# A change to a kernel

A Trainium2 kernel in raw Bass. Each change is traced through the code before it is run; then its result is given, and at the end why.

## The inputs

From the reference program:

~~~python
D_MODEL = 1024
BATCH = 1
SEQ = 256
DEPTH = 2
DN_HEAD_DIM = 128
DN_HEADS = D_MODEL // (2 * DN_HEAD_DIM)
DN_WIDTH = DN_HEADS * DN_HEAD_DIM
DN_CONV = 5
DN_CHUNK = 64
HG_EXPAND = 128
HG_HEAD_DIM = 128
HG_HEADS = D_MODEL // (2 * HG_HEAD_DIM)
HG_KEY_WIDTH = HG_HEADS * HG_EXPAND
HG_VAL_WIDTH = HG_HEADS * HG_HEAD_DIM
HG_CHUNK = 32
D_FF = 2816
FFN_CONV = 3
EPS = 1e-6
IN_SIZES = (3 * DN_WIDTH, DN_WIDTH, 2 * DN_HEADS, 2 * DN_HEADS,
            HG_KEY_WIDTH, HG_KEY_WIDTH, HG_KEY_WIDTH, HG_VAL_WIDTH, HG_VAL_WIDTH,
            D_MODEL, D_MODEL)
IN_COLS = 4 * DN_WIDTH + 4 * DN_HEADS + 3 * HG_KEY_WIDTH + 2 * HG_VAL_WIDTH + 2 * D_MODEL
HEAD_DIM = 64
N_HEADS = D_MODEL // HEAD_DIM
A_KV_HEADS = 4
CMP_BLOCK = 32
CMP_STRIDE = 16
CMP_HIDDEN = 256
SEL_BLOCK = 64
N_SELECT = 16
WINDOW_A = 512
QUERY_BLOCK = 128
B_KV_HEADS = 2
WINDOW_B = 128
N_A_LAYERS = max(1, DEPTH // 2)
CONV_WIDTH = 3
ROPE_THETA = 10000.0
NEG = -1e30
FORCE = 1e6
def setup_inputs(seed=0):
    out = dict(first_inputs(seed))
    for name, value in second_inputs(seed + 1).items():
        if name != "x":
            out[name + "_2"] = value
    return out
def setup_inputs(seed=0):
    import zlib
    import numpy as np
    out = dict(_drawn_inputs(seed))
    spreads = {}
    factors = {'dn_norm': 4.406,
     'hg_norm': 4.816,
     'ffn_conv_bias': 3.147,
     'norm_attn_2': 6.011,
     'norm_ffn_2': 2.77,
     'kv_norm_2': 8.0,
     'b_sinks_2': 9.368,
     'ffn_conv_b_2': 2.82,
     'final_norm_2': 8.061}
    for name, (base, spread) in spreads.items():
        noise = np.random.default_rng([zlib.crc32(name.encode()), seed]).standard_normal(out[name].shape)
        drawn = base * np.exp(spread * noise) if base else spread * noise
        out[name] = jnp.asarray(drawn.astype(out[name].dtype))
    for name, factor in factors.items():
        out[name] = (out[name] * factor).astype(out[name].dtype)
    return out
~~~

## The kernel

This version passes the check below. Parts that the changes do not touch are left out, as marked.

~~~python
import numpy as np
from contextlib import ExitStack
import concourse.bass as bass
from concourse import mybir
F = mybir.dt.float32
R = mybir.dt.float32r
U8 = mybir.dt.uint8
ALU = mybir.AluOpType
ACT = mybir.ActivationFunctionType
AX = mybir.AxisListType.X
NEG = -1e30
EPS = 1e-6
# ... lines 13 to 37 left out
    def up(self, *key, of=None):
        self.n += self.by
        if key:
            self.value[key] = self.n
        if of is not None:
            of.append((self.h, self.n))
        return self.h, self.by
# ... lines 45 to 52 left out
        self.bank, self.former, self.emptied = {}, {}, {}
# ... lines 54 to 58 left out
        self.bank[key], self.former[key] = i, former
        return self.tiles[i]
    def give(self, *key):
        self.free.append((self.bank[key], key))
    def before(self, *key):
        return self.emptied.get(self.former[key], [])
    def out(self, *key):
        return self.emptied.setdefault(key, []) if self.dry else []
# ... lines 67 to 71 left out
    def wait_ge(self, h, v):
        if v > self.seen.get(id(h), 0):
            self.seen[id(h)] = v
            self.e.wait_ge(h, v)
# ... lines 76 to 88 left out
def program(nc, a):
    P_AT, P_W = par_layout()
    ctx = ExitStack()
    with ctx:
# ... lines 93 to 106 left out
        MK = sb("MK", 21 * 128, U8)
# ... lines 108 to 112 left out
        with nc.sbuf_tensor("SB", [128, 13312], F) as SB:
# ... lines 114 to 122 left out
        ps = Banks([ctx.enter_context(nc.psum_tensor(f"PS{i}", [128, 512], F)) for i in range(8)])
        P, A, V, G = (line(f"s_{name}_done") for name in ("pe_group", "act", "dve", "pool"))
# ... lines 125 to 138 left out
        onesrow = ONES[:, 0:1].to_broadcast([128, 256])
# ... lines 140 to 144 left out
        rs2 = rs.unsqueeze(1).to_broadcast([128, 2, 256])
# ... lines 146 to 197 left out
        z_after = [max(i for i in range(b + 16) if slot[i] == NRAW - 1) for b in MIXERS]
        def raw(i):
            return RAW[:, slot[i] * 2048:slot[i] * 2048 + plan[i][1]]
        def half(W, i):
            s = (i % NWS) * 2048
            return W[:, s:s + plan[i][1]]
        def slot_before(i):
            return i - NWS if i >= NWS else None
        q_, k_, vt = SA[:, 0:1024], SA[:, 1024:2048], SA[:, 2048:3072]
        it, hq = SA[:, 3072:4096], SA[:, 4096:5120]
        bb = SA[:, 5120:5120 + 8 * 258].rearrange("p (c t) -> p c t", c=8)
        bk = SA[:, 7184:9232]
        vf = SA[:, 9232:10256]
        qkv = [SA[:, 0:512], SA[:, 512:1024], SA[:, 1024:1536], SA[:, 1536:2048],
               SA[:, 9232:9744], SA[:, 9744:10256]]
        ZR = [SA[:, 9232:10256], SA[:, 0:1024], SA[:, 10256:11280], SA[:, 1024:2048]]
        AT6 = SB[:, 0:3072].rearrange("p (b h n) -> p b h n", b=6, h=4)
        QKT = SB[:, 3072:6144]
        XI, XT = SB[:, 6144:8192], SB[:, 8192:10240]
        YBs = [SB[:, 10240:10752], SB[:, 10752:11264]]
# ... lines 218 to 223 stand in the diff
        AR = [SB[:, 1024:1536], SB[:, 1536:2048]]
        TP = [SB[:, 2048:2560], SB[:, 2560:3072]]
        abT = SB[0:16, 2048:2304]
        sg = SM[:, 40:256]
        lb_, bg, g_, gc = (v3(sg[:, 16 * j:16 * j + 16], 2) for j in range(4))
        gw1, gw2, nea = v3(sg[:, 64:96], 2), v3(sg[:, 96:128], 2), sg[:, 128:136]
        gB = XT.rearrange("p (j c n) -> p j c n", j=2, c=8)
        HT = [[SB[:, 6144 + 512 * m:6656 + 512 * m] for m in range(3)],
              [SB[:, 7680:8192], SB[:, 10240:10752], SB[:, 10752:11264]]]
        Dm = [att[:, 384 * n:384 * n + 384] for n in range(4)]
        QKv = QKT.rearrange("p (d h n) -> p d h n", d=2, h=4)
        MKv = MK[:, :].rearrange("p (k l n) -> p k l n", k=3, l=7)
        XIv, XTv = (x.rearrange("p (d m n) -> p d m n", d=2, m=8) for x in (XIc, XTc))
        YBv = [y.rearrange("p (m n) -> p m n", m=8) for y in YBs]
        attv = att.rearrange("p (h s t) -> p h s t", h=4, s=2)
        HGI = [(kind, lv) for lv in (7, 0, 1, 2, 3, 4, 5, 6) for kind in range(2)]
        TM = [y.rearrange("p (h n) -> p h n", h=4) for y in YBs]
        attc = SB[:, 7168:7680].rearrange("p (m n) -> p m n", m=8)
        attq = att.rearrange("p (h q t) -> p h q t", h=4, q=4)
        vtv = vt.rearrange("p (j h n) -> p j h n", j=2, h=4)
        itv = it.rearrange("p (j h n) -> p j h n", j=2, h=4)
        O, rr, sqo = XI, XT, att
        zg = RAW[:, 2048 * (NRAW - 1):2048 * NRAW]
        gt = [SA[:, o:o + 512] for o in (4096, 4608, 5120, 9728, 10240, 10752)] + [SB[:, 0:512], SB[:, 512:1024]]
        MG = [SB[:, 4096:4608], SB[:, 4608:5120]]
        def at_d(d, j):
            return AT6[:, 4 - (2 * d + j)]
        def at_c(d):
            return AT6[:, 5 if d == 0 else 0]
# ... lines 253 to 260 stand in the diff
            return p.rearrange("p (m n) -> p m n", m=8)
        def own_square(b, of):
            return attq[HALF[b], :, 0:4:3, HALF[of]]
        def heads(x):
            return x.rearrange("p (h s) n -> p h s n", h=4)
        def corner(x, b, kind):
            r, c = ((32, 64), (0, 32)) if kind == 0 else ((0, 32), (32, 64))
            return x[64 * b + r[0]:64 * b + r[1], :, c[0]:c[1]]
        def cut(x, B):
            return x.rearrange("p (h n b) -> p h n b", h=4, b=B)
        FR = [SB[:, 2048 + i * 1024:3072 + i * 1024] for i in range(2)]
        FT = [SB[:, 8704 + i * 1024:9728 + i * 1024] for i in range(2)]
        F1 = [SB[:, 4096 + i * 1024:5120 + i * 1024] for i in range(3)]
        F2 = [SB[:, 4096 + i * 1536:5632 + i * 1536] for i in range(3)]
        Q = SA[:, 0:2048]
        KK, VB = SA[:, 2048:4096], SA[:, 6144:7168]
        RAWQ = SB[:, 4096:6144]
        SN = [SB[:, 12800:13312], SA[:, 8960:9472]]
        TN = [SA[:, 10496:11008], SA[:, 8192:8704]]
        kc_raw, vc_raw = SB[:, 7168:7680], SB[:, 7680:8192]
# ... lines 281 to 316 left out
        def tensor(e):
            w = Waits(e)
            use = iter(range(len(plan)))
            def mm(out, l, r, start, stop):
                return e.matmul(out, l, r, start=start, stop=stop, skip_group_check=True)
            def tr(out, x, k=128):
                return e.transpose(out, x, ident[0:k, 0:k])
            def bank(*key):
                p = ps.take(*key)
                for s in ps.before(*key):
                    w.wait_ge(*s)
                return p
# ... lines 329 to 441 left out
            def mixer(l):
# ... lines 443 to 486 left out
                for h in range(4):
# ... lines 488 to 497 left out
                    last.then_inc(*P.up("ps", st, "kq", h))
                    for d in range(2):
                        c = 4 * d + h
                        p = bank(st, "row", h, d)
                        w.wait_ge(*V["gB", st])
                        w.wait_ge(*V["masks"])
                        x, o, tri_, lo, hi = (0, 1, "TU", slice(0, 128), slice(128, 256)) if d == 0 else \
                            (1, 0, "TL", slice(128, 256), slice(0, 128))
                        mm(p[:, hi], gB[:, x, c], ones, True, False)
                        mm(p[:, hi], gB[:, o, c], cn(tri_), False, False)
                        mm(p[:, lo], gB[:, x, c], cn(tri_), False, False)
                        mm(p[:, lo], *((mb16, id16) if d == 0 else (id16, mb16)), False, True) \
                            .then_inc(*P.up("ps", st, "row", h, d))
                    for d in range(2):
                        ps.give(st, "row", h, d)
                    if h < 2:
                        feat((st, "f", h + 2), st=st)
                    else:
                        tokm((st, "it", h - 2), st)
                        ps.give(st, "it", h - 2)
# ... lines 518 to 543 stand in the diff
                        side_placed(d, 5, 0)
# ... lines 545 to 551 stand in the diff
                    w.wait_ge(*A["y6", st])
                    for d in range(2):
                        side_placed(d, 5, 1)
# ... lines 555 to 561 stand in the diff
                    lv = HGI[2 * g][1]
                    w.wait_ge(*A["z exp", st, 2 * g])
                    w.wait_ge(*V["z mul", st, g])
                    zk, zq = (ZR[m % 4].rearrange("p (h s t) -> p h s t", h=4, s=2) for m in (2 * g, 2 * g + 1))
                    if lv == 7:
                        for s in range(2):
                            p = bank(st, "hg", g, s)
                            for h in range(4):
                                last = mm(p[:, h * 128:h * 128 + 128], zk[:, h, s], zq[:, h, 1 - s], True, True)
                            last.then_inc(*P.up("ps", st, "hg", g, s))
                            ps.give(st, "hg", g, s)
                        return
                    p = bank(st, "hg", g, 1)
                    for m in range(8):
                        h, s = divmod(m, 2)
                        for b in range(2):
                            o = HALF[1 - b if lv == 6 else b]
                            last = mm(p[HALF[b], m * 64:m * 64 + 64], zk[:, h, s, HALF[b]], zq[:, h, s, o], True, True)
                    last.then_inc(*P.up("ps", st, "hg", g, 1))
                    ps.give(st, "hg", g, 1)
                def hg_diag():
                    zv = ZR[2].rearrange("p (h s t) -> p h s t", h=4, s=2)
                    qv = hq.rearrange("p (h s t) -> p h s t", h=4, s=2)
                    w.wait_ge(*V["k sum", st])
                    w.wait_ge(*A["hq", st, 1])
                    p = bank(st, "hgd")
                    for m in range(8):
                        h, s = divmod(m, 2)
                        for o in HALF:
                            last = mm(p[o, m * 64:m * 64 + 64], zv[:, h, s, o], qv[:, h, s, o], True, True)
                    last.then_inc(*P.up("ps", st, "hgd"))
                    ps.give(st, "hgd")
                open_ = {}
                def half_chunk(key, half):
                    if half == 0:
                        open_[key] = (*chunk(), bank(*key))
                    i, wh, wl, p = open_[key]
                    for k in range(4 * half, 4 * half + 4):
                        x = slice(k * 256, k * 256 + 256)
                        x_halves(st, k)
                        for j in range(2):
                            s, o = slice(k * 256 + j * 128, k * 256 + j * 128 + 128), p[:, j * 256:j * 256 + 256]
                            mm(o, wh[:, s], XH[:, x], k == 0 and j == 0, False)
# ... lines 605 to 624 left out
                def w_solve(d, j, rhs):
                    p = bank(st, "ws", d, j)
                    w.wait_ge(*A["vt", st, 1])
                    w.wait_ge(*A["blocks out", st, d])
                    w.wait_ge(*A["solved", st, d])
                    w.wait_ge(*G["zeros", st])
                    for h in range(4):
                        last = mm(p[:, h * 128:h * 128 + 128], XTF[d][:, 4 - 4 * j + h], rhs[:, h], True, True)
                    last.then_inc(*P.up("ps", st, "ws", d, j))
                    ps.give(st, "ws", d, j)
                def cross(d):
                    p = bank(st, "cross", d)
                    w.wait_ge(*A["ws", st, d, d])
                    for h in range(4):
                        last = mm(p[:, h * 128:h * 128 + 128], at_c(d)[:, h], at_d(d, d)[:, h], True, True)
# ... lines 640 to 642 left out
                    p = bank(st, "rr", c)
                    w.wait_ge(*A["sqo", st, c // 2])
                    mm(p[:, :], ones, sqo[:, c * 512:c * 512 + 512], True, True).then_inc(*P.up("ps", st, "rr", c))
                    ps.give(st, "rr", c)
                def outputs(p_):
                    p = bank(st, "o", p_)
                    w.wait_ge(*A["ws", st, 0, 1])
                    w.wait_ge(*A["ws", st, 1, 0])
                    for hh in range(2):
                        h = 2 * p_ + hh
                        o = p[:, hh * 256:hh * 256 + 256]
                        mm(o, at_d(0, 0)[:, h], qk(0, h, 0), True, False)
                        mm(o[:, 128:256], at_d(0, 1)[:, h], qk(0, h, 1), False, False)
                        mm(o, at_d(1, 1)[:, h], qk(1, h, 0), False, False)
                        last = mm(o[:, 0:128], at_d(1, 0)[:, h], qk(1, h, 1), False, True)
                    last.then_inc(*P.up("ps", st, "o", p_))
                    ps.give(st, "o", p_)
                zproj(0, 0)
                zproj(0, 1)
                zproj(1, 0)
# ... lines 663 to 697 stand in the diff
                dn_z6()
                zproj(3, 1)
                w_solve(0, 0, vtv[:, 0])
                w_solve(1, 1, vtv[:, 1])
                gate(0, 0)
                hg(7)
                P.note("hgs", st)
                cross(1)
                cross(0)
                o_hg(0)
                w.wait_ge(*V["tm", st, 0])
                w_solve(0, 1, TM[0])
                o_hg(1)
                w.wait_ge(*V["tm", st, 1])
                w_solve(1, 0, TM[1])
                gate(0, 1)
                gate(1, 0)
                gate(1, 1)
                outputs(0)
                outputs(1)
# ... lines 718 to 746 left out
            def down(st, nxt):
                P.note("sq", nxt)
                def last_squares(blocks):
                    p = ps["sq", nxt]
                    for f in blocks:
# ... lines 752 to 755 left out
                for c in range(11):
# ... lines 757 to 760 left out
                    units = [divmod(4 * c + u, 22) for u in range(4)]
                    order = [(u, f) for u in range(4) for f in range(4)] if c < 10 else \
                        [(u, f) for f in range(4) for u in range(4)]
                    for u, f in order:
                        part, k = units[u]
# ... lines 766 to 795 left out
            def nsa():
# ... lines 797 to 878 left out
                def masked(u):
                    wd = 128 * (u % 2 + 1)
                    for r in range(2):
                        o = v3(bank(st, "sc", u, r)[:, 0:2 * wd], 2)
                        mm(o[:, :, wd - 128:wd], id16, mb16.unsqueeze(1).to_broadcast([128, 2, 128]), True, False)
# ... lines 884 to 955 left out
            def swa():
# ... lines 957 to 975 left out
                def masked(t_):
                    for r in range(2):
                        p = bank(st, "sc", t_, r)
                        mm(p[:, 128:256], id16, mp16, True, False)
                        mm(v3(p[:, 0:512], 2)[:, :, 0:128], id16, mb16.unsqueeze(1).to_broadcast([128, 2, 128]), False, False)
# ... lines 981 to 1050 left out
        def scalar(e):
# ... lines 1052 to 1055 left out
            def cp(out, x, *key, of=None):
                e.copy(out, x).then_inc(*A.up(*key, of=of))
            def tables(name):
                e.preload_act_table_set(name)
            def waits(*pairs):
                for s in pairs:
                    w.wait_ge(*s)
# ... lines 1063 to 1094 left out
            def mixer(l):
# ... lines 1096 to 1190 left out
                def dm_exp(h, d):
# ... lines 1192 to 1194 left out
                    waits(V["dm", st, h, d], V["bg", st])
                    act(dm[:, major], ps[st, "row", h, d][:, 0:256], ACT.Exp, "dm", st, h, d, bias=bg[:, d, c:c + 1],
                        of=ps.out(st, "row", h, d))
                    act(dm[:, minor], dm[:, minor], ACT.Exp, "dm", st, h, d, bias=lb_[:, 1 - d, c:c + 1])
                def ident_in():
                    w.wait_ge(*V["k sum", st, 2])
                    cp(XTc.rearrange("p (m n) -> p m n", m=16), cn("I64", 64).unsqueeze(1).to_broadcast([128, 16, 64]), "ident", st)
                def it_out(c):
                    waits(P["ps", st, "it", c], V["rsT", st])
                    for j in range(2):
                        e.mul(v3(it, 2)[:, j, c * 256:c * 256 + 256], v3(ps[st, "it", c][:, :], 2)[:, j], rsT[:, j:j + 1]) \
                            .then_inc(*A.up("it", st, c, of=ps.out(st, "it", c)))
                for h in range(3):
                    for d in range(2):
                        dm_exp(h, d)
                    if h == 0:
                        rest(0)
                    chunk()
                    if h < 2:
                        logs(h + 1)
# ... lines 1215 to 1234 stand in the diff
                def hg_exp(n):
                    if n < 2:
                        waits(V["bb", st], V["k out", st, 3], V["ref neg", st], P["ps", st, "kq", 3])
                        for h in range(4):
                            z = ZR[n][:, h * 256:h * 256 + 256]
                            left, right, at_ = (bk[:, h * 256:h * 256 + 128], bk[:, 1152 + h * 256:1280 + h * 256], (129, 4)) if n == 0 else \
                                (bb[:, 4 + h, 0:128], bb[:, h, 129:257], (128, 0))
                            b = h if n == 0 else 4 + h
                            act(z[:, 0:128], left, ACT.Exp, "z exp", st, n, bias=bb[:, b, at_[0]:at_[0] + 1], scale=-1.0)
                            act(z[:, 128:256], right, ACT.Exp, "z exp", st, n, bias=NB[:, at_[1] + h:at_[1] + h + 1])
                    elif n < len(HGI):
                        z = ZR[n % 4]
                        w.wait_ge(*V["z in", st, n])
                        act(z, z, ACT.Exp, "z exp", st, n)
                def hg_other():
                    waits(V["pair", st, 3, 0], V["pair", st, 3, 1])
                    for s in range(2):
                        w.wait_ge(*P["ps", st, "hg", 0, s])
                        cp(attv[:, :, s, 128 - s * 128:256 - s * 128], v3(ps[st, "hg", 0, s][:, :], 4), "att", st, of=ps.out(st, "hg", 0, s))
                def hg_last():
                    w.wait_ge(*P["ps", st, "hg", 7, 1])
                    for b in range(2):
                        cp(own_square(b, 1 - b), heads(units(ps[st, "hg", 7, 1][:, :])[HALF[b]]), "att", st, of=ps.out(st, "hg", 7, 1))
                def hg_diag():
                    w.wait_ge(*P["ps", st, "hgd"])
                    cp(attc, units(ps[st, "hgd"][:, :]), "diag", st, of=ps.out(st, "hgd"))
                def squares_out():
                    w.wait_ge(*V["att", st])
                    for b in range(2):
                        cp(own_square(b, b), heads(attc[HALF[b]]), "att", st)
                def solved(d, j):
                    w.wait_ge(*P["ps", st, "ws", d, j])
                    cp(at_d(d, j), v3(ps[st, "ws", d, j][:, :], 4), "ws", st, d, j, of=ps.out(st, "ws", d, j))
# ... lines 1268 to 1307 left out
                chunk()
                it_out(1)
                hg_exp(3)
                chunk()
                hg_diag()
                dn_y(1, 1)
                dn_y(0, 1)
                hg_exp(0)
                hg_exp(1)
                dn_y(1, 2)
                dn_y(0, 2)
                hg_exp(2)
                chunk()
                dn_y(1, 3)
                hg_exp(4)
                hg_other()
                hg_exp(5)
                dn_y(0, 3)
                dn_y(1, 4)
                dn_y(0, 4)
# ... lines 1328 to 1344 stand in the diff
                chunk()
                hg_exp(15)
                dn_z6(1)
                dn_z6(0)
                chunk()
                solved(0, 0)
                hg_exp(14)
                solved(1, 1)
                squares_out()
                hg_last()
                tables("silu_and_others")
                z_silu()
                solved(0, 1)
                ohg_out(0)
                ohg_out(1)
                solved(1, 0)
                tables("natural_log_exp_and_others")
                squares(1)
                chunk()
                chunk()
# ... lines 1365 to 1524 left out
            def nsa():
# ... lines 1526 to 1538 left out
                def both_halves(n):
                    w.wait_ge(*V["rope k", st, n])
                    for h in range(2):
                        cp(KKv[HALF[1 - h], h:4:2, n], KKv[HALF[h], h:4:2, n], "rope k", st, n)
# ... lines 1543 to 1619 left out
            def swa():
# ... lines 1621 to 1636 left out
                for h in range(2):
                    cp(KK[HALF[1 - h], h * 256:h * 256 + 256], KK[HALF[h], h * 256:h * 256 + 256], "rope k", st, 0)
# ... lines 1639 to 1713 left out
        def vector(e):
# ... lines 1715 to 1725 left out
            def cp(out, x, *key, of=None):
                e.tensor_copy(out, x).then_inc(*V.up(*key, of=of))
            def waits(*pairs):
                for s in pairs:
                    w.wait_ge(*s)
# ... lines 1731 to 1817 left out
            def mixer(l):
# ... lines 1819 to 1900 left out
                dtb = par("dt_bias", l * 8, 8).unsqueeze(1).to_broadcast([128, 2, 8])
# ... lines 1902 to 1914 left out
                tt(g_, gw2[:, :, 8:16], nea.unsqueeze(1).to_broadcast([128, 2, 8]), ALU.mult, "g", st)
# ... lines 1916 to 1923 left out
                for j in range(2):
                    cp(gB[:, j], g_[:, j, :].unsqueeze(2).to_broadcast([128, 8, 128]), "gB", st)
# ... lines 1926 to 1928 left out
                def dm_in(h, d):
                    c = 4 * d + h
                    p, dm = ps[st, "row", h, d], Dm[c % 2 + 2 * d]
                    minor, ms, at, m1 = (slice(0, 128), slice(128, 256), 1, "MF") if d == 0 else \
                        (slice(256, 384), slice(0, 128), 0, "MB")
                    waits(P["ps", st, "row", h, d], V["gc", st], V["k", st, 1], *([V["pair", st, h - 2, d]] if h > 1 else []))
                    stt(dm[:, minor], p[:, ms], gc[:, at, c:c + 1], cn(m1), ALU.subtract, ALU.min, "dm", st, h, d,
                        of=ps.out(st, "row", h, d))
                def pair(h, d):
                    c = 4 * d + h
                    dm, pg, pq = Dm[c % 2 + 2 * d], ps[st, "kk", h], ps[st, "kq", h]
                    o = slice(128, 512) if d == 0 else slice(0, 384)
                    b = slice(3, 6) if d == 0 else slice(0, 3)
                    waits(A["dm", st, h, d], P["ps", st, "kq", h])
                    stt(AT6[:, b, h], v3(pg[:, o], 3), -1.0, v3(dm, 3), ALU.mult, ALU.mult, "pair", st, h, d, of=ps.out(st, "kk", h))
                    tt(QKv[:, d, h], pq[:, o], dm, ALU.mult, "pair", st, h, d, of=ps.out(st, "kq", h))
                for h in range(3):
                    forget(h + 1)
                    for d in range(2):
                        dm_in(h, d)
                    for d in range(2):
                        pair(h, d)
                    if h == 0:
                        rest(0)
                    if h < 2:
                        chunk()
                        rest(h + 1)
                def cpred(out, m, data, *key, of=None):
                    e.copy_predicated(out, m, data).then_inc(*V.up(*key, of=of))
                def blocks_turned(out, x, *key):
# ... lines 1959 to 1974 stand in the diff
                    blocks_turned(XTc[:, x], XIc[:, x], "placed", st, d, lv, 1)
                def z_in(n):
                    kind, lv = HGI[n]
                    B = 2 << lv
                    hf = B // 2
                    zv = cut(ZR[n % 4], B)
                    kv = [cut(bk[:, 1024 * d:1024 * d + 1024], B) for d in range(2)]
                    bv = [bb[:, 4 * d:4 * d + 4, (1 if d == 0 else 0):(257 if d == 0 else 256)].rearrange(
                        "p h (n b) -> p h n b", b=B) for d in range(2)]
                    left, right = (bv[0], bv[1]) if kind == 0 else (bv[1], bv[0])
                    refl, refr = (x[:, :, :, hf:hf + 1].to_broadcast([128, 4, 256 // B, hf]) for x in (left, right))
                    if kind == 0:
                        left, right = kv
                    waits(V["bb", st], V["k out", st, 3], P["ps", st, "kq", 3])
                    if n == 2:
                        w.wait_ge(*P["ps", st, "hgd"])
                    elif n > 3:
                        w.wait_ge(*P["ps", st, "hg", n // 2 - 2, 1])
                    tt(zv[:, :, :, 0:hf], refl, left[:, :, :, 0:hf], ALU.subtract)
                    tt(zv[:, :, :, hf:B], right[:, :, :, hf:B], refr, ALU.subtract, "z in", st, n)
# ... lines 1995 to 1999 left out
                def kept(g, after=None):
                    waits(P["ps", st, "hg", g, 1], A["diag", st], *([V["att", st, after]] if after else []))
                    cpred(attc, level_mask(2, HGI[2 * g][1]), units(ps[st, "hg", g, 1][:, :]), "att", st, of=ps.out(st, "hg", g, 1))
# ... lines 2003 to 2051 left out
                placed(1, 1)
                placed(0, 1)
                back(1, 1)
                back(0, 1)
                chunk()
                hg_mul(0)
                zproj(1)
                placed(1, 2)
                back(1, 2)
                z_in(4)
                z_in(5)
                placed(0, 2)
                placed(1, 3)
                back(0, 2)
                chunk()
                hg_mul(2)
                back(1, 3)
                placed(0, 3)
                back(0, 3)
                placed(1, 4)
                back(1, 4)
                z_in(7)
# ... lines 2074 to 2079 stand in the diff
                z_in(8)
                hg_mul(4)
                back(0, 4)
                zproj(2)
                z_in(11)
# ... lines 2085 to 2090 stand in the diff
                kept(4, after=3)
                z_in(15)
                kept(5, after=4)
                kept(6, after=5)
                chunk()
                hg_mul(7)
                zproj(3)
                z_in(14)
                chunk()
                tm_in(1)
                tm_in(0)
                gate(0)
                chunk()
                gate(1)
                chunk()
                output(2)
                lower_y(2)
                gate(2)
                chunk()
                gate(3)
# ... lines 2111 to 2125 left out
                for c in range(2):
# ... lines 2127 to 2134 left out
                    for n in range(2):
                        s = slice((4 * c + 2 * n) * 256, (4 * c + 2 * n) * 256 + 512)
                        w.wait_ge(*P["ps", st, "bhg", c, n])
                        stt(gt[4 + 2 * c + n], gt[4 + 2 * c + n], 1.0, ps[st, "bhg", c, n][:, :], ALU.add, ALU.mult, "m hg", st, c, n,
                            of=ps.out(st, "bhg", c, n))
                        waits(V["m hg", st, c, n], *([A["mg hi", st, 0, n], V["mg lo", st, 0, n]] if c else [P["o", st]]))
# ... lines 2141 to 2272 left out
            def rope_in(st, name, i, x, out, cos, sin, of):
# ... lines 2274 to 2278 left out
                tt(sn, x, sin.unsqueeze(1).to_broadcast([128, n, 256]), ALU.mult, name + " in", st, i, of=of)
                tt(v3(out, n), x, cos.unsqueeze(1).to_broadcast([128, n, 256]), ALU.mult, name + " in", st, i, of=of)
# ... lines 2281 to 2283 left out
            def q_out(st, c):
                s = slice(c * 512, c * 512 + 512)
                waits(G["q turned", st, c] if st == "s" and c > 1 else A["q turned", st, c], V["q in", st, c])
# ... lines 2287 to 2293 left out
            def nsa():
# ... lines 2295 to 2304 left out
                def cmp_in(n):
                    w.wait_ge(*V[("kc raw", "vc raw")[n]])
                    x = (kc_raw, vc_raw)[n].rearrange("p (a i q) -> p a i q", a=2, q=16)
                    for b in range(2):
                        src = HALF[b]
                        for h in range(2):
                            pe = par(("pe_k", "pe_v")[n], 0, 16) if h == b else PE2[:, 16 * n:16 * n + 16]
                            pe = pe.unsqueeze(1).unsqueeze(1).to_broadcast([128, 2, 15, 16])
                            tt(cxg[n][HALF[h], b], x[src, :, h:h + 15, :], pe[src], ALU.add, "cx", st, n)
# ... lines 2314 to 2320 left out
                def k_out(n):
                    waits(A["k turned", st, n], V["k in", st, n])
                    for h in range(2):
                        tt(KKv[HALF[h], h:4:2, n], v3(KU[n], 2)[HALF[h]], v3(TN[n], 2)[HALF[h]], ALU.subtract, "rope k", st, n)
# ... lines 2325 to 2345 left out
                w.wait_ge(*G["hid 0"])
# ... lines 2347 to 2349 left out
                for kt in range(2):
                    for hf in range(2):
                        cp(hidE[:, (2 * kt + hf) * 128:(2 * kt + hf) * 128 + 128].rearrange("p (g r c) -> p g r c", g=2, r=4),
                           hid[:, 1, kt, 2 * hf:2 * hf + 2].unsqueeze(2).to_broadcast([128, 2, 4, 16]), "hidE")
# ... lines 2354 to 2359 left out
                for hf in range(2):
                    tt(VCp[:, hf * 512:hf * 512 + 512].rearrange("p (t c) -> p t c", t=4),
                       ps[st, "vcc"][:, hf * 128:hf * 128 + 128].unsqueeze(1).to_broadcast([128, 4, 128]),
# ... lines 2363 to 2366 left out
                cc = C[:, CN_CC:CN_CC + 15].unsqueeze(1).to_broadcast([128, 4, 15])
                cs = C[:, CN_CS:CN_CS + 15].unsqueeze(1).to_broadcast([128, 4, 15])
# ... lines 2369 to 2372 left out
                waits(V["kc rot"], G["KC 0"])
# ... lines 2374 to 2380 left out
                def cmp_soft(part):
                    o4 = pcv[:, :, :, 0:15]
                    o = PC.rearrange("p (h n) -> p h n", n=16)[:, :, 0:15]
                    cm = C[:, CN_CM:CN_CM + 32].rearrange("p (j n) -> p j n", j=2)[:, :, 0:15].unsqueeze(2).to_broadcast([128, 2, 16, 15])
                    cvm = C[:, CN_CV:CN_CV + 32].rearrange("p (j n) -> p j n", j=2)[:, :, 0:15].unsqueeze(2).to_broadcast([128, 2, 16, 15])
                    if part == 0:
# ... lines 2387 to 2392 left out
                        tt(o, o, st1.unsqueeze(2).to_broadcast([128, 32, 15]), ALU.subtract, "pc in")
# ... lines 2394 to 2404 left out
                    tt(o, o, st2.unsqueeze(2).to_broadcast([128, 32, 15]), ALU.mult, "pc")
# ... lines 2406 to 2448 left out
            def swa():
# ... lines 2450 to 2458 left out
                for h in range(2):
                    tt(KK[HALF[h], h * 256:h * 256 + 256], KU[0][HALF[h], 0:256], TN[0][HALF[h], 0:256], ALU.subtract, "rope k", st, 0)
# ... lines 2461 to 2469 left out
                def tops(t_):
# ... lines 2471 to 2481 left out
                    c = nsink[:, 2 * t_:2 * t_ + 2].unsqueeze(2).to_broadcast([128, 2, 2])
# ... lines 2483 to 2554 left out
            for n, (lo, hi) in enumerate(last_parts):
                waits(A["rs", "fin2"], A["xg", hi - 1])
                o, x = (t[:, lo * 256:hi * 256].rearrange("p (b t) -> p b t", t=256) for t in (dst, XG))
                tt(o, x, rs.unsqueeze(1).to_broadcast([128, hi - lo, 256]), ALU.mult, "out", n)
# ... lines 2559 to 2582 left out
                    e.dma_start(PE2[:, 0:32], a["pe2"]).then_inc(*s_pe2.up("pe2"))
                    for s in fence("f0", "f1"):
                        w.wait_ge(*s)
                    e.dma_start(CW[0], a["cmp_w1"][0]).then_inc(*s_cw[0].up("cw"))
                if i == CMP_LOADS:
                    for s in fence("f0", "n"):
                        w.wait_ge(*s)
                    e.dma_start(CW[2], a["cmp_w1"][2]).then_inc(*s_cw[2].up("cw"))
                    e.dma_start(CW[1], a["cmp_w1"][1]).then_inc(*s_cw[1].up("cw"))
                if i == CMP_LOADS + 1:
                    e.dma_start(CW[3], a["cmp_w1"][3]).then_inc(*s_cw[3].up("cw"))
                    e.dma_start(W2, a["cmp_w2"]).then_inc(*s_w2.up("w2"))
                    e.dma_start(MV, a["mv"]).then_inc(*s_mv.up("mv"))
                load(i)
            for n, (lo, hi) in enumerate(last_parts):
                w.wait_ge(*V["out", n])
                e.dma_start(a["out"][:, lo * 256:hi * 256], dst[:, lo * 256:hi * 256]).then_inc(*s_out.up("out"))
            w.wait_ge(*s_out["out"])
        def gpsimd(e):
            w = Waits(e)
# ... lines 2603 to 2612 stand in the diff
            zeros(KC, "KC 0")
            for i in (2, 3):
                w.wait_ge(*V["q in", "s", i])
                w.wait_ge(*V["rope q", "s", i - 2])
                for j in range(4):
                    e.tensor_copy(TN[i % 2][QUART[j], 0:512], SN[i % 2][QUART[j ^ 1], 0:512]).then_inc(*G.up("q turned", "s", i))
        for count in (tensor, scalar, vector, gpsimd, sync):
            count(Blank())
        ps.dry = False
        ps.restart()
        for s in lines:
            s.restart()
        block = ctx.enter_context(nc.Block())
        @block.sync
        def _(e):
            sync(e)
        @block.tensor
        def _(e):
            tensor(e)
        @block.scalar
# ... lines 2633 to 2640 left out
def constants():
# ... lines 2642 to 2644 left out
    cn = np.zeros((128, CN_W), f)
# ... lines 2646 to 2668 left out
    mk = np.zeros((128, 3, 7, 128), f)
    for lv in range(7):
        b = 2 << lv
        same = s // b == t // b
        sr, tr = s % b >= b // 2, t % b >= b // 2
        mk[:, 0, lv] = same & sr & ~tr
        mk[:, 1, lv] = same & ~sr & tr
        mk[:, 2, lv] = same & (sr != tr)
    r, c = np.arange(128)[:, None], np.arange(512)[None, :]
    for kind in range(3):
        for b in range(2):
            mk[64 * b:64 * b + 64, kind, :, 0:64] = mk[64 * b:64 * b + 64, kind, :, 64 * b:64 * b + 64]
# ... lines 2681 to 2696 left out
    cp = i["a_cmp_pos_2"][0]
# ... lines 2698 to 2703 left out
        pe(cp[0]), pe(cp[1])], axis=1))
# ... lines 2705 to 2731 left out
def kernel(**inputs):
# ... lines 2733 to 2736 left out
    aps = {n: nc.dram_tensor(n, x.shape, mybir.dt.from_np(x.dtype), kind="ExternalInput").ap()
           for n, x in arrays.items()}
    aps["out"] = nc.dram_tensor("out", (128, 2048), F, kind="ExternalOutput").ap()
# ... lines 2740 to 2743 left out
~~~

## The check

Each version is built for the chip and then run in the instruction-level simulator with its race detector on. The run must end, and the outputs must be finite and agree with the reference within bounds. A version can fail by a data race, a semaphore race, a deadlock, NaN or inf, wrong values, a read of memory that it has not written, or a refusal by the build. The simulator fills memory that was never written with NaN and refuses most reads of bytes that still belong to an earlier tile.

## Change 1, to the kernel above

~~~diff
--- before.py
+++ after.py
@@ -218,6 +218,8 @@
         XTc, XIc = SB[:, 6144:7168], SB[:, 8192:9216]
         XTF = [x.rearrange("p (m n) -> p m n", m=8) for x in (SB[:, 8192:9216], SB[:, 9216:10240])]
         HALF = (slice(0, 64), slice(64, 128))
+        XTS = SB[:, 7680:8192].rearrange("p (d m n) -> p d m n", d=2, m=4)
+        YH = [y.rearrange("p (r m n) -> p r m n", r=2, m=4) for y in YBs]
         att = SB[:, 11264:13312]
         rq = att
         CV = [SB[:, 0:512], SB[:, 512:1024]]
@@ -253,8 +255,10 @@
         def qk(d, h, part):
             lo, hi = ((128, 384), (0, 128))[part] if d == 0 else ((0, 256), (256, 384))[part]
             return QKv[:, d, h, lo:hi]
-        def level_mask(kind, lv):
-            return MKv[:, kind, lv, 0:64].unsqueeze(1).to_broadcast([128, 8, 64])
+        def place(b, m):
+            return (m + 4 * b) % 8
+        def level_mask(kind, lv, n=8):
+            return MKv[:, kind, lv, 0:64].unsqueeze(1).to_broadcast([128, n, 64])
         def block_mask(b, kind, lv, n):
             return MKv[HALF[b], kind, lv, 0:64].unsqueeze(1).to_broadcast([64, n, 64])
         def units(p):
@@ -518,26 +522,39 @@
                     ps.give(st, "kk", h)
                     ps.give(st, "kq", h)
                 def side_placed(d, lv, side):
-                    w.wait_ge(*(A if lv == 5 else V)["placed", st, d, lv, side])
+                    w.wait_ge(*(A if (lv, side) == (5, 0) else V)["placed", st, d, lv, side])
+                def row_banks(name, d, lv):
+                    return [bank(st, name, lv, r) if d else ps[st, name, lv, r] for r in range(2)]
+                def give_rows(name, d, lv):
+                    if d == 0:
+                        for r in range(2):
+                            ps.give(st, name, lv, r)
                 def dn_y(d, lv):
                     w.wait_ge(*V["pair", st, 3, d])
                     side_placed(d, lv - 1, 0)
-                    p = bank(st, "y", d, lv)
-                    for m in range(8):
-                        for h in HALF:
-                            last = mm(p[h, m * 64:m * 64 + 64], at_d(d, 1 - m // 4)[h, m % 4, h], XIv[h, d, m], True, True)
+                    p = row_banks("y", d, lv)
+                    for m in range(4):
+                        o = slice(d * 256 + m * 64, d * 256 + m * 64 + 64)
+                        for f in range(2):
+                            for b in range(2):
+                                last = mm(p[b][HALF[b ^ f], o], at_d(d, 1 - f)[HALF[b], m, HALF[b]],
+                                          XIv[HALF[b], d, place(b, m + 4 * f)], True, True)
                     last.then_inc(*P.up("ps", st, "y", d, lv))
-                    ps.give(st, "y", d, lv)
-                def dn_z(d, lv, side):
+                    give_rows("y", d, lv)
+                def dn_z(d, lv):
                     w.wait_ge(*A["y", st, d, lv])
                     side_placed(d, lv - 1, 1)
-                    p = bank(st, "z", d, lv, side)
-                    for m in range(8):
-                        for h in HALF:
-                            x, y = XTv[h, d, m], YBv[d][h, m]
-                            last = mm(p[h, m * 64:m * 64 + 64], *((x, y) if side == 0 else (y, x)), True, True)
-                    last.then_inc(*P.up("ps", st, "z", d, lv, side))
-                    ps.give(st, "z", d, lv, side)
+                    w.wait_ge(*G["shifted", st, d, lv - 1])
+                    p = row_banks("z", d, lv)
+                    for m in range(4):
+                        o = slice(d * 256 + m * 64, d * 256 + m * 64 + 64)
+                        for f in range(2):
+                            for b in range(2):
+                                r = b ^ f
+                                x = XTS[HALF[r], d, m] if f else XTv[HALF[b], d, place(b, m)]
+                                last = mm(p[r][HALF[b], o], x, YH[d][HALF[r], b, m], True, True)
+                    last.then_inc(*P.up("ps", st, "z", d, lv))
+                    give_rows("z", d, lv)
                 def dn_y6():
                     p = bank(st, "y6")
                     for d in range(2):
@@ -545,7 +562,7 @@
                     for m in range(8):
                         for d in range(2):
                             last = mm(p[HALF[1 - d], m * 64:m * 64 + 64], at_d(d, 1 - m // 4)[HALF[d], m % 4, HALF[1 - d]],
-                                      XIv[HALF[d], d, m], True, True)
+                                      XIv[HALF[d], d, place(d, m)], True, True)
                     last.then_inc(*P.up("ps", st, "y6"))
                     ps.give(st, "y6")
                 def dn_z6():
@@ -555,7 +572,7 @@
                     p = bank(st, "z6")
                     for m in range(8):
                         for d in range(2):
-                            last = mm(p[HALF[d], m * 64:m * 64 + 64], YBv[0][HALF[1 - d], m], XTv[HALF[1 - d], d, m], True, True)
+                            last = mm(p[HALF[d], m * 64:m * 64 + 64], YBv[0][HALF[1 - d], m], XTv[HALF[1 - d], d, place(1 - d, m)], True, True)
                     last.then_inc(*P.up("ps", st, "z6"))
                     ps.give(st, "z6")
                 def hg(g):
@@ -663,35 +680,33 @@
                 hg_diag()
                 dn_y(1, 1)
                 dn_y(0, 1)
-                dn_z(1, 1, 0)
-                dn_z(0, 1, 0)
+                dn_z(1, 1)
+                dn_z(0, 1)
                 zproj(1, 1)
                 dn_y(1, 2)
                 dn_y(0, 2)
-                dn_z(1, 2, 0)
+                dn_z(1, 2)
                 hg(0)
                 dn_y(1, 3)
-                dn_z(0, 2, 0)
-                dn_z(1, 3, 0)
+                dn_z(0, 2)
+                dn_z(1, 3)
                 zproj(2, 0)
                 dn_y(0, 3)
                 dn_y(1, 4)
-                dn_z(0, 3, 0)
-                dn_z(1, 4, 0)
+                dn_z(0, 3)
+                dn_z(1, 4)
                 dn_y(0, 4)
                 hg(1)
-                dn_z(0, 4, 0)
+                dn_z(0, 4)
                 dn_y(1, 5)
                 hg(2)
-                dn_z(1, 5, 0)
-                dn_z(1, 5, 1)
+                dn_z(1, 5)
                 dn_y(0, 5)
                 zproj(2, 1)
                 hg(3)
-                dn_z(0, 5, 0)
+                dn_z(0, 5)
                 hg(4)
                 dn_y6()
-                dn_z(0, 5, 1)
                 zproj(3, 0)
                 hg(5)
                 hg(6)
@@ -1215,20 +1230,23 @@
                         rest(h + 1)
                 def dn_y(d, lv):
                     waits(P["ps", st, "y", d, lv], V["k sum", st, 3] if d == 0 else V["bb", st])
-                    cp(YBv[d], units(ps[st, "y", d, lv][:, :]), "y", st, d, lv, of=ps.out(st, "y", d, lv))
+                    for r in range(2):
+                        cp(YBs[d][:, r * 256:r * 256 + 256], ps[st, "y", lv, r][:, d * 256:d * 256 + 256], "y", st, d, lv,
+                           of=ps.out(st, "y", lv, r))
                 def dn_y6():
                     w.wait_ge(*P["ps", st, "y6"])
                     cp(YBv[0], units(ps[st, "y6"][:, :]), "y6", st, of=ps.out(st, "y6"))
-                def dn_z5(d, side):
-                    kind = d if side == 0 else 1 - d
-                    w.wait_ge(*P["ps", st, "z", d, 5, side])
-                    for b in range(2):
-                        cp(corner((XIv, XTv)[side][:, d], b, kind), corner(units(ps[st, "z", d, 5, side][:, :]), b, kind),
-                           "placed", st, d, 5, side, of=ps.out(st, "z", d, 5, side))
+                def dn_z5(d):
+                    w.wait_ge(*P["ps", st, "z", d, 5])
+                    for r in range(2):
+                        z = ps[st, "z", 5, r][:, d * 256:d * 256 + 256].rearrange("p (m n) -> p m n", m=4)
+                        for b in range(2):
+                            cp(corner(XIv[:, d, 4 * r:4 * r + 4], b, d), corner(z, b, d), "placed", st, d, 5, 0, of=ps.out(st, "z", 5, r))
                 def blocks_out(d):
-                    waits(A["placed", st, d, 5, 1], P["ps", st, "row", 3, 1] if d else P["ps", st, "y6"])
-                    for b in range(2):
-                        cp(XTF[d][HALF[b], :, HALF[b]], XTv[HALF[b], d], "blocks out", st, d)
+                    waits(V["placed", st, d, 5, 1], P["ps", st, "row", 3, 1] if d else P["ps", st, "y6"])
+                    cp(XTF[d][HALF[0], :, HALF[0]], XTv[HALF[0], d], "blocks out", st, d)
+                    for f in range(2):
+                        cp(XTF[d][HALF[1], 4 * f:4 * f + 4, HALF[1]], XTv[HALF[1], d, 4 - 4 * f:8 - 4 * f], "blocks out", st, d)
                 def dn_z6(d):
                     w.wait_ge(*P["ps", st, "z6"])
                     cp(XTF[d][HALF[d], :, HALF[1 - d]], units(ps[st, "z6"][:, :])[HALF[d]], "solved", st, d, of=ps.out(st, "z6"))
@@ -1328,17 +1346,15 @@
                 dn_y(1, 5)
                 hg_exp(7)
                 hg_exp(6)
-                dn_z5(1, 1)
+                dn_z5(1)
                 dn_y(0, 5)
                 hg_exp(9)
                 hg_exp(8)
+                dn_z5(0)
                 blocks_out(1)
-                dn_z5(1, 0)
-                dn_z5(0, 0)
                 hg_exp(11)
                 hg_exp(10)
                 hg_exp(13)
-                dn_z5(0, 1)
                 hg_exp(12)
                 dn_y6()
                 blocks_out(0)
@@ -1959,16 +1975,24 @@
                     e.transpose(out, x).then_inc(*V.up(*key))
                 def dn_first(d):
                     waits(A["ident", st], V["pair", st, 3, d])
-                    for b in range(2):
-                        cpred(XTv[HALF[b], d].rearrange("p (j h) n -> p j h n", j=2),
-                              block_mask(b, 1 - d, 0, 4).unsqueeze(1).to_broadcast([64, 2, 4, 64]),
-                              AT6[HALF[b], 3 - 2 * d:5 - 2 * d, :, HALF[b]], "placed", st, d, 0, 1)
+                    cpred(XTv[HALF[0], d].rearrange("p (j h) n -> p j h n", j=2),
+                          block_mask(0, 1 - d, 0, 4).unsqueeze(1).to_broadcast([64, 2, 4, 64]),
+                          AT6[HALF[0], 3 - 2 * d:5 - 2 * d, :, HALF[0]], "placed", st, d, 0, 1)
+                    for f in range(2):
+                        cpred(XTv[HALF[1], d, 4 - 4 * f:8 - 4 * f], block_mask(1, 1 - d, 0, 4), at_d(d, 1 - f)[HALF[1], :, HALF[1]],
+                              "placed", st, d, 0, 1)
                 def dn_first_back(d):
                     w.wait_ge(*V["placed", st, d, 0, 1])
                     blocks_turned(XIc[:, d * 512:d * 512 + 512], XTc[:, d * 512:d * 512 + 512], "placed", st, d, 0, 0)
                 def placed(d, lv):
-                    w.wait_ge(*P["ps", st, "z", d, lv, 0])
-                    cpred(XIv[:, d], level_mask(d, lv), units(ps[st, "z", d, lv, 0][:, :]), "placed", st, d, lv, 0, of=ps.out(st, "z", d, lv, 0))
+                    w.wait_ge(*P["ps", st, "z", d, lv])
+                    for r in range(2):
+                        z = ps[st, "z", lv, r][:, d * 256:d * 256 + 256].rearrange("p (m n) -> p m n", m=4)
+                        cpred(XIv[:, d, 4 * r:4 * r + 4], level_mask(d, lv, 4), z, "placed", st, d, lv, 0, of=ps.out(st, "z", lv, r))
+                def back5(d):
+                    w.wait_ge(*A["placed", st, d, 5, 0])
+                    for b in range(2):
+                        blocks_turned(corner(XTv[:, d], b, 1 - d), corner(XIv[:, d], b, d), "placed", st, d, 5, 1)
                 def back(d, lv):
                     x = slice(d * 512, d * 512 + 512)
                     w.wait_ge(*V["placed", st, d, lv, 0])
@@ -2074,6 +2098,7 @@
                 kept(1)
                 placed(0, 4)
                 z_in(6)
+                back5(1)
                 kept(2, after=1)
                 z_in(9)
                 hg_mul(3)
@@ -2085,6 +2110,7 @@
                 kept(3, after=2)
                 z_in(10)
                 z_in(13)
+                back5(0)
                 z_in(12)
                 hg_mul(5)
                 hg_mul(6)
@@ -2603,10 +2629,19 @@
             def zeros(out, *key):
                 e.memset(out, 0.0).then_inc(*G.up(*key))
                 w.wait_ge(*G[key])
+            def shifted(st, d, lv):
+                w.wait_ge(*V["k out", st, 3])
+                w.wait_ge(*V["placed", st, d, lv, 1])
+                for b in range(2):
+                    e.tensor_copy(XTS[HALF[1 - b], d], XTv[HALF[b], d, place(b, 4):place(b, 4) + 4]).then_inc(*G.up("shifted", st, d, lv))
             for st in ("m0", "m1"):
-                for d in (1, 0):
-                    w.wait_ge(*(P["ps", st, "row", 3, 1] if d else P["ps", st, "y6"]))
-                    zeros(XTF[d][HALF[1 - d], :, HALF[d]], "zeros", st)
+                w.wait_ge(*P["ps", st, "row", 3, 1])
+                zeros(XTF[1][HALF[0], :, HALF[1]], "zeros", st)
+                for lv in range(5):
+                    for d in (1, 0):
+                        shifted(st, d, lv)
+                w.wait_ge(*P["ps", st, "y6"])
+                zeros(XTF[0][HALF[1], :, HALF[0]], "zeros", st)
             for s in (*fence("f0", "n"), P["ps", "sq", "n"]):
                 w.wait_ge(*s)
             zeros(SB[:, 10240:10496], "hid 0")
~~~

### Trace

1. The diff, hunk by hunk.
 - New views: `XTS` = SB[:, 7680:8192]; `YH` views `YBs`.
 - `place(b, m)` is new; `level_mask` gains `n`.
 - PE `dn_y`, `dn_z`: two banks per level, shared by d=1 and d=0, columns `d*256` on; `dn_z` loses its side 1 and waits on `G["shifted", ...]`.
 - `dn_y6`, `dn_z6` index through `place`; the PE order drops the side-1 calls.
 - ACT: `dn_y` copies two 256-column halves; `dn_z5(d)` writes only `XIv`; `blocks_out` waits on V.
 - ACT order changes.
 - V: `dn_first` split by partition half; `placed` per bank; new `back5`, called twice.
 - GpSimd: `shifted` copies for levels 0 to 4, zeros around them.

2. Are the unit indices consistent? `place(1, 0..3)` = 4..7 and `place(1, 4..7)` = 0..3; `place(0, m)` = m. In `dn_y`, block b and half f give output in bank b, partitions `HALF[b ^ f]`, so ACT stores it at `YH[HALF[b^f], b, m]`. In `dn_z`, r = b^f and the read is `YH[d][HALF[r], b, m]`, the same element. Output lands in bank r, partitions `HALF[b]`, and `placed` writes `XIv[HALF[b], d, 4r+m]`. For b=1, f=0, r=1 that is slot 4+m = `place(1, m)`; for b=1, f=1, r=0 it is slot m = `place(1, m+4)`. For b=0 the slots are m and 4+m. All agree.

3. Does the shifted operand hold the right units? `shifted` copies `XTv[HALF[b], d, place(b,4):place(b,4)+4]` to `HALF[1-b]`: slots 4:8 for b=0, 0:4 for b=1. `dn_z` with f=1 reads `XTS[HALF[r], d, m]`, r=1-b, which is unit m+4 of block b. `dn_first` fills `XTv[HALF[1], d, 4 - 4f:8 - 4f]` from `at_d(d, 1-f)`, and `blocks_out` undoes the swap for partitions 64-127. Values are right in these lines.

4. Is `XTS` overwritten while PE still reads it? For levels 1 to 4, `shifted(st, d, lv)` waits on `V["placed", st, d, lv, 1]`, done by `back(d, lv)`, which follows `placed(d, lv)`, which waits on `P["ps", st, "z", d, lv]`. The previous reads are complete. Levels 0 to 4 are produced and `dn_z` levels 1 to 5 consume them. Columns 7680:8192 are also `HT[1][0]`; the wait on `V["k out", st, 3]` stands in front, and the lines that use `HT` are left out, so that part stays open.

5. Does bank sharing run out of banks or cycle? The fullest stretch is around `dn_y(1,3)`: z level 2 and y level 3 hold four banks; `dn_z(0,2)` gives two before `dn_z(1,3)` takes two. An open `zproj` adds one. Eight suffice. Banks y/1 are given in `dn_y(0,1)` and their copies wait only on already issued matmuls.

6. Do row tiles collide? `dn_y` writes bank b only from rows `HALF[b]`; `dn_z` writes bank r only from rows `HALF[r]`. Each bank gets one row tile, so this pair is safe.

7. Do PE and ACT meet in one shared bank? The PE order is `dn_y(1, 1)`, `dn_y(0, 1)`, `dn_z(1, 1)`. `dn_y(1,1)` writes columns 256:512 of banks ("y",1,0) and ("y",1,1), then increments P. ACT then reads `ps[st, "y", 1, r][:, 256:512]`. Meanwhile `dn_y(0,1)` waits only for `V["pair", st, 3, 0]` and `placed` (0, 0, 0), does not call `bank` because d is 0, and writes columns 0:256 of the same banks, all four quadrants. The first PE wait on that ACT copy is `A["y", st, 1, 1]`, in `dn_z(1,1)`, afterwards. Level 2 repeats it: `dn_y(1, 2)`, `dn_y(0, 2)`. The Trainium skill's PSUM page states that a PE write and a ScalarE read in one bank and quadrant collide even at disjoint columns, with wrong read data. Before the change each (d, lv) had its own bank.

8. And for z? `dn_z(1,1)` then `dn_z(0,1)`: V's `placed(1,1)` reads columns 256:512 while PE writes 0:256. `dn_z(0,1)` waits on `A["y", st, 0, 1]` and level-0 `placed` and `shifted`, none after V's `placed(1,1)`. Same conflict. Level 3 is closed: `dn_y(1,4)` waits on `placed` (1, 3, 0) before `dn_z(0,3)`. So ordering is there at some levels and missing at others.

9. Does `back5(0)` read bytes that someone overwrites? It reads `corner(XIv[:, 0], b, 0)`: for b=1 partitions 96:128, columns 8192+64m to 8192+64m+31, m = 0..7. `XTF[0]` is SB[:, 8192:9216]. GpSimd runs `zeros(XTF[0][HALF[1], :, HALF[0]], ...)`: partitions 64:128, columns 8192+128k to +63. For m=0, 2, 4, 6 the bytes overlap.

10. What orders that memset after the read? GpSimd waits on `P["ps", st, "y6"]` and earlier on `shifted(0,4)`, which needs only V `placed` (0, 4, 1). PE's `dn_y6` waits on `side_placed(d, 5, 0)`, now an ACT count; `back5(0)` waits on the same `A["placed", st, 0, 5, 0]`. Thus `back5(0)` on V and `dn_y6` on PE start from one event, in parallel. PE's `hg(4)` needs `hg_mul(4)`, which V issues well before `back5(0)`. No printed wait joins V's `back5(0)` to the memset. Formerly XT's level-5 corners came from PSUM through ACT, so only PE still had to finish with `XIc`, and y6 covered it. This one does not close.

11. Does `blocks_out(0)` have the same gap? It waits on `V["placed", st, 0, 5, 1]`, the last increment of `back5(0)`, and on y6. Closed; only the memset is loose.

12. `back5` corner arithmetic: XI kind 0 covers rows 32:64, columns 0:32; XT kind 1 covers rows 0:32, columns 32:64. A block transpose of 32×32 units between them is right. The Trainium skill does not say whether the strided three-dimensional operand is accepted for a Vector transpose, a small residual risk of refusal.

13. Weighing. Two unordered pairs stand in the printed code: PE writes beside ACT and V accesses in a shared bank from level 1 on, and the GpSimd memset over `XIc` bytes that `back5(0)` reads. Both are structural, missing on every schedule as orderings. The index algebra is sound, so wrong values are secondary. The expected failure is a race report.

Verdict before the run: it fails with a data race (chance of passing: 10 in 100).

### Result

The version failed with a data race.

~~~text
PsumBankConflict: PSUM bank conflict (core 0): PE WRITE(PS5) and the earlier Activation READ(PS5) both use PSUM bank 5, partitions 0-31, and nothing orders them: the earlier instruction is Activation instruction #149 and engine PE is only synchronized with Activation instructions through #146.
Prior Instruction I-12993 : ACT TensorCopy wait:S[s_pe_group_done]>=40 out=[dt.float32@SB_set+10752:[[13312, 128], [1, 256]]] in=[dt.float32@PS5_set+256:[[512, 128], [1, 256]]]  update:S[s_act_done]++1
Current Instruction I-1722 :  PE Matmult wait:S[s_dve_done]>=192 out=[dt.float32@PS5_set:[[512, 64], [1, 64]]] in=[dt.float32@SB_set+8192:[[13312, 64], [1, 64]], dt.float32@SB_set+1536:[[13312, 64], [1, 64]]] start_tensor_calc=True stop_tensor_calc=True tile_size=(64, 64) tile_position=(0, 0) 
~~~

## Trying a fix

Step 7: `Prior` is ACT's `dn_y(1, 1)` copy, r = 0 (PS5+256 into `YBs[1]`, SB+10752); `Current` is PE's `dn_y(0, 1)`, reading `XIc` at SB+8192. PE needs that copy's count first. Steps 8 and 10 need `placed` and `back5(0)` ordered likewise.

~~~diff
--- before.py
+++ after.py
@@ -533,4 +533,6 @@
                     w.wait_ge(*V["pair", st, 3, d])
                     side_placed(d, lv - 1, 0)
+                    if d == 0:
+                        w.wait_ge(*A["y", st, 1, lv])
                     p = row_banks("y", d, lv)
                     for m in range(4):
@@ -546,4 +548,6 @@
                     side_placed(d, lv - 1, 1)
                     w.wait_ge(*G["shifted", st, d, lv - 1])
+                    if d == 0:
+                        side_placed(1, lv, 0)
                     p = row_banks("z", d, lv)
                     for m in range(4):
@@ -2642,4 +2646,5 @@
                         shifted(st, d, lv)
                 w.wait_ge(*P["ps", st, "y6"])
+                w.wait_ge(*V["placed", st, 0, 5, 1])
                 zeros(XTF[0][HALF[1], :, HALF[0]], "zeros", st)
             for s in (*fence("f0", "n"), P["ps", "sq", "n"]):
~~~

PE now writes the d = 0 columns only after every d = 1 read of that bank, and the memset follows `back5(0)`, with `back5(1)` earlier on V. Each awaited operation precedes its d = 0 partner on ACT or V, so the printed order shows no cycle. The bank total is unchanged. The remaining risk is mainly the left-out users of `HT[1][0]`, whose bytes `XTS` takes, and left-out V lines before `placed(1, 1)`. Chance of passing: 77 in 100.

The patched version passed the check.

The run confirms the patched version in the simulator (it was not run on a chip). The patch cures the fault and keeps the shared banks. It gives up the overlap of PE's d = 0 matmuls with the d = 1 read, at the levels where no earlier wait ordered them already. The `placed` and memset waits follow from the code; no run tested either alone. The forecast's `HT` risk rested on left-out lines; no race showed there.

## Why change 1 failed

The message reports the unordered pair, and the rule behind it is on the Trainium skill's PSUM page: a PE write and a ScalarE read in one bank and quadrant collide even at disjoint columns when they overlap in time, and the reader mostly gets wrong data.

Before the change each (d, lv) took its own bank through `bank(...)`, where `ps.before` waits for the former readers. With `if d else ps[st, name, lv, r]`, d = 0 writes the banks that d = 1 took, with no wait for the readers of d = 1.

The trace in hindsight. The forecast was right, and step 7 decided it. Four slips leave the verdict as it is. Step 5 says the copies wait only on already issued matmuls, but `dn_y` on ACT also waits on `V["k sum", st, 3]` or `V["bb", st]`. Step 10 calls `side_placed(d, 5, 0)` "now an ACT count", but it was one before the change too, by `(A if lv == 5 else V)`. Also in step 10: `shifted(0,4)` "needs only V `placed` (0, 4, 1)"; it also waits on `V["k out", st, 3]`, which orders nothing after `back5(0)`. Step 13's "from level 1 on" is too wide: from level 3 on `dn_z(1, lv)`, which waits on `A["y", st, 1, lv]`, stands before `dn_y(0, lv)` in the PE order, so the y banks are open only at levels 1 and 2.

Step 8's z conflict and step 10's memset were not reported. The patched version closes both, by `side_placed(1, lv, 0)` and by `w.wait_ge(*V["placed", st, 0, 5, 1])`. The pass leaves no refusal of the `back5` transpose that step 12 doubted.

To carry over. When two work streams are packed into column halves of one PSUM bank, check that each PE write into one half is ordered, before or after, against each ScalarE or VectorE access of the other half in the same quadrant, since conflicts go by bank and quadrant and not by column.
